# A change to a kernel

A Trainium2 kernel in raw Bass. Each change is traced through the code before it is run; then its result is given, and at the end why.

## The inputs

From the reference program:

~~~python
D_MODEL = 1024
BATCH = 1
SEQ = 256
DEPTH = 1
CHUNK = 64
D_MIX = D_MODEL
GM_GROUPS = 8
GM_GROUP_DIM = 64
GM_WIDTH = GM_GROUPS * GM_GROUP_DIM
GM_BLOCK = 128
DN_HEADS = 4
DN_HEAD_DIM = 128
DN_WIDTH = DN_HEADS * DN_HEAD_DIM
DN_CONV = 4
D_IN = 2 * GM_WIDTH + 4 * DN_WIDTH + 2 * DN_HEADS
D_FF = 2816
EPS = 1e-6
MEM_LEN = 256
FFN_RES_WEIGHT = 0.5
CONV_A_WIDTH = D_MODEL
CONV_A_K = 3
SSM_D_INNER = 2 * D_MODEL
SSM_HEAD_DIM = 64
SSM_HEADS = SSM_D_INNER // SSM_HEAD_DIM
SSM_GROUPS = 4
SSM_STATE = 128
SSM_CONV_K = 4
SSM_CHUNK = 128
SSM_CONV_CH = SSM_D_INNER + 2 * SSM_GROUPS * SSM_STATE
XATTN_HEADS = 4
XATTN_HEAD_DIM = D_MODEL // XATTN_HEADS
XATTN_SCALE = 1.0 / math.sqrt(XATTN_HEAD_DIM)
IN_SIZES = (CONV_A_WIDTH, CONV_A_WIDTH, CONV_A_WIDTH,
            SSM_D_INNER, SSM_CONV_CH, SSM_HEADS,
            D_MODEL, D_MODEL)
D_IN_PROJ = sum(IN_SIZES)
IN_SPLITS = tuple(int(v) for v in np.cumsum(IN_SIZES)[:-1])
_drawn_inputs = setup_inputs
def setup_inputs(seed=0):
    out = dict(first_inputs(seed))
    for name, value in second_inputs(seed + 1).items():
        if name != "x":
            out[name + "_2"] = value
    return out
def setup_inputs(seed=0):
    import zlib
    import numpy as np
    out = dict(_drawn_inputs(seed))
    spreads = {}
    factors = {'gm_ln_g': 2.677,
     'gm_ln_b': 6.944,
     'ffn1_norm_2': 5.396,
     'mix_norm_2': 2.768,
     'ssm_conv_b_2': 4.702,
     'ssm_d_2': 64.0,
     'ssm_norm_2': 19.15,
     'xattn_norm_2': 8.0,
     'mem_norm_2': 8.0,
     'ffn2_norm_2': 21.521,
     'final_norm_2': 7.933}
    for name, (base, spread) in spreads.items():
        noise = np.random.default_rng([zlib.crc32(name.encode()), seed]).standard_normal(out[name].shape)
        drawn = base * np.exp(spread * noise) if base else spread * noise
        out[name] = __import__('jax').numpy.asarray(drawn.astype(out[name].dtype))
    for name, factor in factors.items():
        out[name] = (out[name] * factor).astype(out[name].dtype)
    return out
~~~

## The kernel

This version passes the check below. Parts that the changes do not touch are left out, as marked.

~~~python
from contextlib import ExitStack
import numpy as np
import concourse.bass as bass
from concourse import mybir
F32 = mybir.dt.float32
F32R = mybir.dt.float32r
BF16 = mybir.dt.bfloat16
ALU = mybir.AluOpType
ACT = mybir.ActivationFunctionType
P = 128
T = 256
NT = T // P
D = 1024
KD = D // P
# ... lines 15 to 17 left out
NCH = DFF // CH
RING = 4
SLOT = 2048
EPS = 1e-6
GM_G, GM_C, GM_W = 8, 64, 512
H1, DH1 = 4, 128
TAPS1 = 4
CONV_A_K = 3
SSM_IN, SSM_HD, SSM_H, SSM_G, SSM_N = 2048, 64, 32, 4, 128
HPG = SSM_H // SSM_G
# ... lines 28 to 34 stand in the diff
        self.name, self.granules, self.g, self.n = name, granules, g, 512
def plan_stream():
    units, count = {}, [0]
    full = [(0, 1, 2, 3), (4, 5, 6, 7)]
    def add(name, granules=full):
        units[name] = Unit(name, granules, count[0])
        count[0] += len(granules)
    def add_ffn(f):
        for c in range(NCH):
            add(f"ffn{f}.up{c}")
        for half in range(2):
            add(f"ffn{f}.down{half}.0")
            add(f"ffn{f}.down{half}.1", [(8, 9, 10, 11), (12, 13, 14, 15)])
            add(f"ffn{f}.down{half}.2", [(16, 17, 18, 19), (20, 21)])
# ... lines 49 to 79 left out
def build(nc, w, out, row_scratch):
    units = plan_stream()
# ... lines 82 to 85 left out
        at = place[0]
        place[0] += size + 31 & ~31
        return nc.alloc_sbuf_tensor_at(name, shape, dt, offset=at)
    ident = sb("ident", [P, P])
    up_to = sb("up_to", [P, P])
    ones = sb("ones", [P, P])
    gain = sb("gain", [P, 7, KD])
# ... lines 93 to 104 left out
    sb_small = {
# ... lines 106 to 108 left out
        "ba_raw": sb("ba_raw", [P, KD, 8]),
        "ba_both": sb("ba_both", [P, KD, 2, 8], F32R),
# ... lines 111 to 114 left out
    m2_small = {
        "ssm_conv": sb("ssm_conv_w", [P, 24, SSM_CONV_K]),
        "ssm_bias": sb("ssm_bias", [P, 24]),
        "conv_a": sb("conv_a_w", [P, KD, CONV_A_K]),
# ... lines 119 to 122 left out
    mem_gain = sb("mem_gain", [P, KD])
    mem_ss = sb("mem_ss", [P, 2 * NT])[:, :]
    mem_r = sb("mem_r", [P, NT])[:, :]
    raw = sb("raw", [P, RING, SLOT])
    whi = sb("whi", [P, RING, SLOT], F32R)
    wlo = sb("wlo", [P, RING, SLOT], F32R)
    x = sb("x", [P, NT, D])
    xT = sb("xT", [P, KD, 2, T], F32R)
    xT_hi, xT_lo = xT[:, :, 0, :], xT[:, :, 1, :]
# ... lines 132 to 139 left out
    x_first = cell("x_first", 14, [P, KD, T])
# ... lines 141 to 144 left out
    work = nc.alloc_psum_tensor("work", [P, 4, 512], F32)
# ... lines 146 to 148 left out
    ident_loaded, params_loaded = sem("ident_loaded"), sem("params_loaded")
    raw_ready = [sem(f"raw_ready{s}") for s in range(RING)]
    hi_ready = sem("hi_ready")
    lo_even, lo_odd = sem("lo_even"), sem("lo_odd")
# ... lines 153 to 155 left out
    xhi_done, xlo_done = sem("xhi_done"), sem("xlo_done")
# ... lines 157 to 159 left out
    half_const = sem("half_const")
    silu_done, h_done = sem("silu_done"), sem("h_done")
    hidt_done, hidhi_done, hidlo_done = sem("hidt_done"), sem("hidhi_done"), sem("hidlo_done")
    final1_loaded = sem("final1_loaded")
    final_gained, gained_squared, x_rescaled = sem("final_gained"), sem("gained_squared"), sem("x_rescaled")
    out_stored = sem("out_stored")
    S = Signals(nc, ctx)
    block = ctx.enter_context(nc.Block())
    def wait(eng, s, value, it=None, per=0):
        eng.wait_ge(s, value if it is None else it * per + value)
    def wait_lo(eng, g, it=None):
        wait(eng, lo_odd if g % 2 else lo_even, g // 2 + 1 + FIRST_LO[g % 2], it, RING // 2)
    def wait_unit_done(eng, u, it=None):
        wait(eng, gran_done, u.g + len(u.granules), it, RING)
    def granule(buf, u, i):
        kts = u.granules[i]
        return buf[:, (u.g + i) % RING, 0:len(kts) * u.n].rearrange("p (k n) -> p k n", n=u.n)
    def pair(q):
        return [acc[:, 2 * q + t, :] for t in range(NT)]
    def load(sp, u, i, tile, it=None):
        g = u.g + i
        if g >= RING:
            wait_lo(sp, g - RING, it)
        kt0, n = u.granules[i][0] * u.n, len(u.granules[i]) * u.n
        sp.dma_start(raw[:, g % RING, 0:n], tile[:, kt0:kt0 + n]).then_inc(raw_ready[g % RING], 16)
# ... lines 185 to 192 stand in the diff
        act.activation(first_piece(whi, granule, kts), first_piece(raw, granule, kts), ACT.Copy).then_inc(signal, 1)
    def split_lo_first(eng, granule, kts, ready, signal):
        eng.wait_ge(*ready)
        eng.tensor_tensor(first_piece(wlo, granule, kts), first_piece(raw, granule, kts),
                          first_piece(whi, granule, kts).bitcast(F32), ALU.subtract).then_inc(signal, 1)
    def round_first(act, kt):
        act.activation(xT_hi[:, kt, :], x_first[:, kt, :], ACT.Copy, scale=gain[:, 0, kt:kt + 1]).then_inc(xhi_done, 1)
    def rest_first(dve, kt):
        dve.wait_ge(xhi_done, kt + 1)
        dve.scalar_tensor_tensor(out=xT_lo[:, kt, :], in0=x_first[:, kt, :], scalar=gain[:, 0, kt:kt + 1],
                                 in1=xT_hi[:, kt, :].bitcast(F32), op0=ALU.mult,
                                 op1=ALU.subtract).then_inc(xlo_done, 1)
    def split_hi(act, u, i, it=None):
        g = u.g + i
        wait(act, raw_ready[g % RING], 16 * (g // RING + 1), it, 16)
        if g >= RING:
            wait(act, gran_done, g - RING + 1, it, RING)
        act.activation(granule(whi, u, i), granule(raw, u, i), ACT.Copy).then_inc(hi_ready, 1)
    def split_lo(eng, u, i, it=None):
        g = u.g + i
        wait(eng, hi_ready, g + 1 + FIRST_HI, it, RING)
        eng.tensor_tensor(granule(wlo, u, i), granule(raw, u, i), granule(whi, u, i).bitcast(F32),
                          ALU.subtract).then_inc(lo_odd if g % 2 else lo_even, 1)
    def multiply(pe, u, i, xhi, xlo, banks, start, stop, it=None, after_k=None, k0=0):
        wait_lo(pe, u.g + i, it)
        hi, lo = granule(whi, u, i), granule(wlo, u, i)
        kts = u.granules[i]
        for j, kt in enumerate(kts):
            kt -= k0
            for t in range(NT):
                first, last = start and j == 0, stop and j == len(kts) - 1
                mm = triple(pe, banks[t][:, 0:u.n], xhi, xlo, kt, t, hi[:, j, :], lo[:, j, :], first, last)
            if after_k is not None and j in after_k:
                after_k[j]()
        mm.then_inc(gran_done, 1)
    def triple(pe, to, xhi, xlo, kt, t, hi, lo, first, last):
        tok = slice(t * P, (t + 1) * P)
        pe.matmul(to, xhi[:, kt, tok], hi, start=first, stop=False)
# ... lines 231 to 246 stand in the diff
        wait_lo(pe, u.g + i)
        hi, lo = granule(whi, u, i), granule(wlo, u, i)
        kts = u.granules[i]
        for t in range(NT):
            for j, kt in enumerate(kts):
                mm = triple(pe, banks[t], xhi, xlo, kt, t, hi[:, j, :], lo[:, j, :], False, j == len(kts) - 1)
            mm.then_inc(gran_done, 1)
    def transpose_x(pe, b, half):
# ... lines 255 to 258 left out
        for k in range(4):
            for t in range(NT):
# ... lines 261 to 263 left out
                tr = pe.transpose(bank[:, at:at + P], x[:, t, c:c + P], ident[:, :])
# ... lines 265 to 283 left out
    def round_xt(act, b, half):
        act.wait_ge(xt_done, 2 * (b - 1) + half + 1)
        for k in range(4):
            kt = 4 * half + k
            act.activation(xT_hi[:, kt, :], xt_tile(half, k), ACT.Copy,
                           scale=gain[:, b, kt:kt + 1]).then_inc(xhi_done, 1)
    def rest_xt(dve, b, half):
        for k in range(4):
            kt = 4 * half + k
            if k % 2 == 0:
                dve.wait_ge(xhi_done, 8 * b + kt + 2)
            st = dve.scalar_tensor_tensor(out=xT_lo[:, kt, :], in0=xt_tile(half, k),
                                          scalar=gain[:, b, kt:kt + 1],
                                          in1=xT_hi[:, kt, :].bitcast(F32), op0=ALU.mult, op1=ALU.subtract)
        st.then_inc(xlo_done, 1)
    def residual(dve, b, half, u, banks, alpha):
        residual_half(dve, b, half, u.g + len(u.granules), banks, alpha)
    def residual_half(dve, b, half, granules, banks, alpha):
# ... lines 302 to 305 left out
        for t in range(NT):
            c = slice(half * 512, (half + 1) * 512)
            st = dve.scalar_tensor_tensor(out=x[:, t, c], in0=banks[t], scalar=alpha, in1=x[:, t, c],
                                          op0=ALU.mult, op1=ALU.add)
        st.then_inc(resid_done, 1)
    def apply_final1(dve, half):
        c = slice(half * 512, (half + 1) * 512)
# ... lines 313 to 344 left out
        link(pool, pool.tensor_scalar(msg[:, :], msg[:, :], 1.0 / D, EPS, ALU.mult, ALU.add))
        link(pool, pool.tensor_tensor(rstd_both[:, :], msg[:, :], minus_half[:, 0:NT], ALU.pow))
        pool.tensor_tensor(rstd[:, :], rstd_both[:, :], rstd_final[:, :], ALU.mult).then_inc(rstd_ready, 1)
    TURNS = 3
    def ffn_loads(sp, f):
        up_tiles, down_tiles = w[f"t_ffn{f}_up"], w[f"t_ffn{f}_down"]
        def up(c, it=None):
            tile = up_tiles[c] if it is None else up_tiles[bass.ds(it * 2 + c, 1)].rearrange("a p n -> (a p) n")
# ... lines 353 to 368 stand in the diff
            up(0)
            up(1)
        with sp.Fori(0, 4) as it:
            up(2, it)
            up(3, it)
        up(10)
        for half in range(2):
            for j in range(3):
                for i in range(2):
                    load(sp, units[f"ffn{f}.down{half}.{j}"], i, down_tiles[half])
# ... lines 379 to 381 left out
    def ffn_hidden_t(pe, f, c, it=None):
        n = NCH * f + c
        wait(pe, h_done, 2 * (n + 1), it, 4)
        if n >= 2:
            wait(pe, hidlo_done, n - 1, it, 2)
        bank = work[:, c % 2, :]
        for kt in range(2):
            for t in range(NT):
                tr = pe.transpose(bank[:, kt * T + t * P:kt * T + (t + 1) * P],
                                  hidden[:, c % 2, t, kt * P:(kt + 1) * P], ident[:, :])
        tr.then_inc(hidt_done, 1)
    def ffn_tensor(pe, f):
        b = FFN_NORM[f]
        def up(c, it=None, halfway=None, after_k=None):
            n = NCH * f + c
            u = units[f"ffn{f}.up{c}"]
            if c >= 2:
                wait(pe, h_done, 2 * (n - 1), it, 4)
            multiply(pe, u, 0, xT_hi, xT_lo, ffn_banks(f, c), True, False, it, after_k)
            if halfway is not None:
                halfway()
            multiply(pe, u, 1, xT_hi, xT_lo, ffn_banks(f, c), False, True, it)
        def second_half():
            transpose_x(pe, b, 1)
        if f == 0:
            multiply_first(pe, units["ffn0.up0"], ffn_banks(0, 0))
            pe.wait_ge(ident_loaded, 16)
# ... lines 409 to 416 stand in the diff
        up(9, halfway=lambda: ffn_hidden_t(pe, f, 8))
        up(10, halfway=lambda: ffn_hidden_t(pe, f, 9))
        for half in range(2):
            banks = ffn_banks(f, NCH + half)
            if half == 0:
                pe.wait_ge(h_done, 2 * (NCH * f + 10))
            else:
                pe.wait_ge(h_done, 2 * (NCH * f + 11))
            for j in range(3):
                u = units[f"ffn{f}.down{half}.{j}"]
                if j == 2:
                    pe.wait_ge(hidlo_done, NCH * f + 11)
                elif half == 0 and j == 0:
                    pe.wait_ge(hidlo_done, NCH * f + 10)
                multiply(pe, u, 0, hid_hi, hid_lo, banks, j == 0, False)
                if half == 0 and j == 0:
                    ffn_hidden_t(pe, f, 10)
                if half == 1 and j == 0 and b + 1 != B_OUT:
                    transpose_x(pe, b + 1, 0)
                if f == 3 and half == 1 and j == 2:
                    multiply_by_token(pe, u, 1, hid_hi, hid_lo, banks)
                else:
                    multiply(pe, u, 1, hid_hi, hid_lo, banks, False, j == 2)
    def ffn_scalar(act, f, next_units):
        b = FFN_NORM[f]
        def silu(c, it=None):
            n = NCH * f + c
            wait_unit_done(act, units[f"ffn{f}.up{c}"], it)
            if n:
                wait(act, h_done, 2 * n, it, 4)
# ... lines 447 to 449 left out
        def round_hidden(c, it=None):
            n = NCH * f + c
            wait(act, hidt_done, n + 1, it, 2)
            at = slice(2 * c, 2 * c + 2) if it is None else bass.ds(it * 4 + 2 * c, 2)
            act.activation(hid_hi[:, at, :].rearrange("p k t -> p (k t)"), work[:, c % 2, :],
                           ACT.Copy).then_inc(hidhi_done, 1)
        def step(c, it=None):
            silu(c - 1, it)
            split_hi(act, units[f"ffn{f}.up{c + 1}"], 0, it)
            round_hidden(c - 1, it)
            split_hi(act, units[f"ffn{f}.up{c + 1}"], 1, it)
        if b:
# ... lines 462 to 468 stand in the diff
            square_x(act, 0, 1)
        act.wait_ge(rstd_ready, b + 1)
        if b == B_FFN2:
            rescale_x(act)
        step(1)
        step(2)
        with act.Fori(0, TURNS) as it:
# ... lines 476 to 478 left out
        down = [units[f"ffn{f}.down{half}.{j}"] for half in range(2) for j in range(3)] + next_units
        silu(9)
        split_hi(act, down[0], 0)
        round_hidden(9)
        split_hi(act, down[0], 1)
        silu(10)
        split_hi(act, down[1], 0)
        round_hidden(10)
        split_hi(act, down[1], 1)
        for j in (2, 3):
            split_hi(act, down[j], 0)
            split_hi(act, down[j], 1)
# ... lines 491 to 493 left out
        split_hi(act, down[4], 0)
        if b + 1 != B_OUT:
            round_xt(act, b + 1, 0)
        split_hi(act, down[4], 1)
        for u in down[5:]:
            split_hi(act, u, 0)
            split_hi(act, u, 1)
        if b + 1 != B_OUT:
            square_x(act, b + 1, 1)
    def ffn_vector(dve, f, next_units):
        b = FFN_NORM[f]
        def product(c, it=None):
            n = NCH * f + c
            if n >= 2:
                wait(dve, hidt_done, n - 1, it, 2)
            for t in range(NT):
                wait(dve, silu_done, 2 * n + t + 1, it, 4)
# ... lines 511 to 513 left out
        def rest_hidden(c, it=None):
            n = NCH * f + c
            wait(dve, hidhi_done, n + 1, it, 2)
            at = slice(2 * c, 2 * c + 2) if it is None else bass.ds(it * 4 + 2 * c, 2)
            flat = "p k t -> p (k t)"
            dve.tensor_tensor(hid_lo[:, at, :].rearrange(flat), work[:, c % 2, :],
                              hid_hi[:, at, :].rearrange(flat).bitcast(F32), ALU.subtract).then_inc(hidlo_done, 1)
        def step(c, it=None):
            product(c - 1, it)
            split_lo(dve, units[f"ffn{f}.up{c + 1}"], 0, it)
# ... lines 524 to 530 stand in the diff
            step(3, it)
            step(4, it)
        step(9)
        down = [units[f"ffn{f}.down{half}.{j}"] for half in range(2) for j in range(3)] + next_units
        product(9)
        split_lo(dve, down[0], 0)
        rest_hidden(9)
        product(10)
        split_lo(dve, down[1], 0)
        rest_hidden(10)
        split_lo(dve, down[2], 0)
        split_lo(dve, down[3], 0)
# ... lines 543 to 545 left out
        split_lo(dve, down[4], 0)
        if b + 1 != B_OUT:
            rest_xt(dve, b + 1, 0)
        for u in down[5:]:
            split_lo(dve, u, 0)
        if b + 1 != B_OUT:
            residual(dve, b + 1, 1, down[5], ffn_banks(f, NCH + 1), 0.5)
        if b + 1 == B_FFN2:
            apply_final1(dve, 1)
# ... lines 555 to 562 stand in the diff
        with pool.Fori(0, TURNS) as it:
            step(3, it)
            step(4, it)
        step(9)
        for half in range(2):
            for j in range(3):
                split_lo(pool, units[f"ffn{f}.down{half}.{j}"], 1)
        for u in next_units:
            split_lo(pool, u, 1)
# ... lines 572 to 633 left out
    def step(name):
        engine, n = STEP[name]
        steps_made[engine] += 1
        assert steps_made[engine] == n, f"{name} is out of order"
        return S[engine + "_steps"]
# ... lines 639 to 643 left out
    def dwait(dve, n=None):
        dve.wait_ge(S["dve_chain"], dve_count[0] if n is None else n)
# ... lines 646 to 660 left out
    def to_features(pe, src, n):
        for blk in range(4):
            for t in range(NT):
                tr = pe.transpose(work[:, n + blk // 2, (blk % 2) * T + t * P:(blk % 2) * T + (t + 1) * P],
                                  src[:, t, blk * P:(blk + 1) * P], ident[:, :])
        return tr
    def to_tokens(pe, src, n):
        for t in range(NT):
            for blk in range(4):
                tr = pe.transpose(work[:, n + t, blk * P:(blk + 1) * P], src[:, blk, t * P:(t + 1) * P],
                                  ident[:, :])
# ... lines 672 to 703 left out
    def m1_loads(sp):
        for j, name in enumerate(("k", "q", "v", "gv", "gu", "z")):
            for i in range(2):
                load(sp, units["m1." + name], i, w["t_m1_in"][(3, 2, 4, 1, 0, 5)[j]])
        for name in ("out_a", "out_b"):
            for i in range(2):
                load(sp, units["m1." + name], i, w["t_m1_out"][i])
    def narrow_product(pe, both, n):
        for kt in range(KD):
            mm = pe.matmul(work[0:2 * n, 3, :], both[:, kt, :, :].rearrange("p a n -> p (a n)"),
                           xT[:, kt, :, :].rearrange("p a t -> p (a t)"), start=kt == 0, stop=kt == KD - 1)
        mm.then_inc(S["narrow_product"], 1)
# ... lines 716 to 718 left out
    def narrow_tokens(pe, n, count, pick, dst):
        pe.wait_ge(S["narrow_copied"], count)
        for t in range(NT):
            for part in range(2):
                c = part * T + t * P
                mm = pe.matmul(dst(t), narrow_sum[0:2 * n, c:c + P], pick, start=part == 0, stop=part == 1)
        return mm
    def m1_banks(j):
        return pair((j + 1) % 2)
    def per_head(pe, t, lhsT, rhs, n):
        for h in range(H1):
            mm = pe.matmul(work[:, n, h * P:(h + 1) * P], lhsT(h), rhs(h), start=True, stop=True)
        return mm
    def level_products(pe, level, part):
        for t in range(NT):
            n = H1 * t
            if part == 0:
# ... lines 736 to 739 left out
                mm = per_head(pe, t, lambda h: lowT[:, n + h, :], lambda h: inv[:, n + h, :], 2 + t)
                mm.then_inc(S["corr_product"], 1)
            elif part == 1:
                pe.wait_ge(S["corr_ready"], NT * (level - 1) + t + 1)
                if level < LEVELS - 1:
                    mm = per_head(pe, t, lambda h: invT[:, n + h, :], lambda h: corr[:, n + h, :], 2 + t)
                    mm.then_inc(S["inv_product"], 1)
            elif level < LEVELS - 1:
                pe.wait_ge(S["inv_ready"], NT * level + t + 1)
                for h in range(H1):
                    tr = pe.transpose(work[:, 2 + t, h * P:(h + 1) * P], inv[:, n + h, :], ident[:, :])
                tr.then_inc(S["invT_product"], 1)
            else:
                mm = per_head(pe, t, lambda h: corr[:, n + h, :], lambda h: invT[:, n + h, :], 2 + t)
                mm.then_inc(S["invT_product"], 1)
    def level_updates(dve, level, part):
        mask = level_mask[:, level, :].rearrange("p (a b) -> p a b", a=1).broadcast_to([P, H1, P])
        for t in range(NT):
            n = slice(H1 * t, H1 * t + H1)
# ... lines 759 to 762 left out
            elif part == 1 and level < LEVELS - 1:
                dve.wait_ge(S["inv_product"], NT * (level - 1) + t + 1)
                dve.tensor_tensor(inv[:, n, :], inv[:, n, :], product, ALU.subtract).then_inc(S["inv_ready"], 1)
            elif part == 2 and level < LEVELS - 1:
                dve.wait_ge(S["invT_product"], NT * (level - 1) + t + 1)
                dve.tensor_copy(invT[:, n, :], product).then_inc(S["invT_ready"], 1)
            elif part == 2:
# ... lines 770 to 774 left out
    def m1_tensor(pe):
        at = {}
        def run(name, j, pre=None):
            if pre is not None:
                pre()
            u = units["m1." + name]
            for i in range(2):
                sides = {k: at[(name, i, k)] for k in range(4) if (name, i, k) in at}
                if name == "k":
                    pe.wait_ge(xlo_done, FIRST_XLO + 2 * B_MIX1 + i + 1)
                multiply(pe, u, i, xT_hi, xT_lo, m1_banks(j), i == 0, i == 1, None, sides)
# ... lines 786 to 797 left out
        def gram():
            pe.wait_ge(*once("k_tok_ready"))
            for t in range(NT):
                tok = slice(t * P, (t + 1) * P)
                mm = per_head(pe, t, lambda h: k_feat[:, h, tok], lambda h: k_feat[:, h, tok], 2 + t)
            mm.then_inc(step("gram_done"), 1)
# ... lines 804 to 817 left out
        def low_transposed():
            pe.wait_ge(S["low_ready"], NT)
            for n in range(S8):
                tr = pe.transpose(work[:, 2 + n // H1, (n % H1) * P:(n % H1 + 1) * P], low[:, n, :], ident[:, :])
# ... lines 822 to 825 left out
        def scores():
            pe.wait_ge(S["v_beta_ready"], NT)
            for t in range(NT):
                tok = slice(t * P, (t + 1) * P)
                mm = per_head(pe, t, lambda h: k_feat[:, h, tok], lambda h: q_feat[:, h, tok], t)
            mm.then_inc(step("scores_done"), 1)
# ... lines 832 to 834 left out
        def gm_mix():
# ... lines 836 to 838 left out
            for t in range(NT):
                for g in range(GM_G):
                    c = slice(g * GM_C, (g + 1) * GM_C)
                    mm = pe.matmul(work[:, t, c], gm_wT[:, g, :], gm_v[:, t, c], start=True, stop=True)
            mm.then_inc(step("gm_mixed"), 1)
# ... lines 844 to 846 left out
        tok1 = slice(P, 2 * P)
# ... lines 848 to 862 left out
        def chain3():
            pe.wait_ge(S["state_ready"], 2)
            for h in range(H1):
                c = slice(h * P, (h + 1) * P)
                pe.matmul(work[:, 2, c], invT[:, H1 + h, :], v_beta[:, 1, c], start=True, stop=False)
                mm = pe.matmul(work[:, 2, c], minus_wT[:, c], state1[:, c], start=False, stop=True)
            mm.then_inc(step("v_new1_product"), 1)
# ... lines 870 to 905 left out
        assert next(steps, None) is None
# ... lines 907 to 933 left out
    def m1_scalar(act):
        b = B_MIX1
        wt = lambda base: (lambda blk, tap: m1_conv[:, base + blk, tap:tap + 1])
        def evac(name, j, dst, func=ACT.Copy, signal=None):
            wait_unit_done(act, units["m1." + name])
            for t in range(NT):
                act.activation(dst[:, t, :], m1_banks(j)[t], func, scale=rstd[:, t:t + 1]).then_inc(signal, 1)
            act.wait_ge(signal, evac.counts.setdefault(id(signal), 0) + NT)
            evac.counts[id(signal)] += NT
            act.sem_inc(S["acc_read"], 1)
        evac.counts = {}
        def splits(name):
            split_hi(act, units["m1." + name], 0)
            split_hi(act, units["m1." + name], 1)
# ... lines 948 to 957 left out
        evac("k", 0, proj[:, 0, :, :], signal=S["proj_ready"])
# ... lines 959 to 963 left out
        split_hi(act, units["m1.v"], 0)
# ... lines 965 to 975 left out
        split_hi(act, units["m1.v"], 1)
# ... lines 977 to 982 left out
        evac("q", 1, proj[:, 1, :, :], signal=S["proj_ready"])
# ... lines 984 to 989 left out
        split_hi(act, units["m1.gv"], 0)
        act.wait_ge(*once("q_proj_t"))
        conv_first(act, 0, q_feat, TAPS1, wt(0))
        split_hi(act, units["m1.gv"], 1)
# ... lines 994 to 998 left out
        evac("v", 2, proj[:, 0, :, :], signal=S["proj_ready"])
        split_hi(act, units["m1.gu"], 0)
# ... lines 1001 to 1004 left out
        split_hi(act, units["m1.gu"], 1)
# ... lines 1006 to 1008 left out
        split_hi(act, units["m1.z"], 0)
# ... lines 1010 to 1020 left out
        split_hi(act, units["m1.z"], 1)
        evac("gu", 4, gm_u, ACT.Gelu_apprx_tanh, S["gm_u_ready"])
        split_hi(act, units["m1.out_a"], 0)
# ... lines 1024 to 1029 left out
        split_hi(act, units["m1.out_a"], 1)
# ... lines 1031 to 1045 left out
        split_hi(act, units["m1.out_b"], 0)
        split_hi(act, units["m1.out_b"], 1)
# ... lines 1048 to 1052 left out
        split_hi(act, u, 0)
        square_x(act, B_FFN1, 0)
        round_xt(act, B_FFN1, 0)
        split_hi(act, u, 1)
        square_x(act, B_FFN1, 1)
        act.dma_start(gfinal_row[:, :], w["r_final"][0:1, :].broadcast_to([P, D])).then_inc(final1_loaded, 16)
    def m1_vector(dve):
# ... lines 1060 to 1069 left out
        split_lo(dve, units["m1.q"], 0)
# ... lines 1071 to 1076 left out
        split_lo(dve, units["m1.v"], 0)
# ... lines 1078 to 1105 left out
        for t in range(NT):
            n = slice(H1 * t, H1 * t + H1)
# ... lines 1108 to 1131 left out
        eye = ident[:, :].rearrange("p (a b) -> p a b", a=1).broadcast_to([P, H1, P])
# ... lines 1133 to 1135 left out
        for t in range(NT):
            n = slice(H1 * t, H1 * t + H1)
            dlink(dve.tensor_tensor(inv[:, n, :], low[:, n, :], m0, ALU.mult))
        dwait(dve)
        for t in range(NT):
            n = slice(H1 * t, H1 * t + H1)
            dve.tensor_tensor(inv[:, n, :], eye, inv[:, n, :], ALU.subtract).then_inc(S["inv_ready"], 1)
        split_lo(dve, units["m1.gv"], 0)
        dve.wait_ge(*once("lowT_t"))
        for t in (1, 0):
            n = slice(H1 * t, H1 * t + H1)
# ... lines 1147 to 1152 left out
        for t in range(NT):
            n = slice(H1 * t, H1 * t + H1)
# ... lines 1155 to 1167 left out
        split_lo(dve, units["m1.gu"], 0)
# ... lines 1169 to 1193 left out
        for t in range(NT):
            n = slice(H1 * t, H1 * t + H1)
            dve.tensor_tensor(flat(attnT[:, n, :]), flat(attnT[:, n, :]), bank(t), ALU.mult).then_inc(S["attnT_ready"], 1)
        level_steps(1)
        split_lo(dve, units["m1.z"], 0)
# ... lines 1199 to 1205 left out
        split_lo(dve, units["m1.out_a"], 0)
# ... lines 1207 to 1221 left out
        for t in range(NT):
            for h in range(H1):
                n, c = H1 * t + h, slice(h * P, (h + 1) * P)
# ... lines 1225 to 1227 left out
        split_lo(dve, units["m1.out_b"], 0)
# ... lines 1229 to 1233 left out
        split_lo(dve, units["ffn1.up0"], 0)
# ... lines 1235 to 1237 left out
    def m1_pool(pool):
# ... lines 1239 to 1242 left out
        split_lo(pool, units["m1.q"], 1)
        split_lo(pool, units["m1.v"], 1)
# ... lines 1245 to 1254 left out
        split_lo(pool, units["m1.gv"], 1)
# ... lines 1256 to 1259 left out
        split_lo(pool, units["m1.gu"], 1)
# ... lines 1261 to 1286 left out
        split_lo(pool, units["m1.z"], 1)
# ... lines 1288 to 1295 left out
        split_lo(pool, units["m1.out_a"], 1)
# ... lines 1297 to 1313 left out
        split_lo(pool, units["m1.out_b"], 1)
        split_lo(pool, units["ffn1.up0"], 1)
# ... lines 1316 to 1326 left out
    yaT_hi = cell("yaT_hi", 15, [P, KD, T], F32R)
    yaT_lo = cell("yaT_lo", 17, [P, KD, T], F32R)
    mT_hi = cell("mT_hi", 15, [P, KD, T], F32R)
    mT_lo = cell("mT_lo", 17, [P, KD, T], F32R)
# ... lines 1331 to 1334 left out
    dt_both = cell("dt_both", 21, [P, KD, 2, SSM_H], F32R)
    dt_hi, dt_lo = dt_both[:, :, 0, :], dt_both[:, :, 1, :]
    dt_raw = cell("dt_raw", 21, [P, KD, SSM_H], plus=2048)
# ... lines 1338 to 1355 left out
    def await_read(eng, name):
        if name in READ_BY_VECTOR:
            eng.wait_ge(S["dve_read"], NT * (READ_BY_VECTOR.index(name) + 1))
        else:
            eng.wait_ge(S["act_read"], NT * (READ_BY_SCALAR.index(name) + 1))
# ... lines 1361 to 1364 left out
    def m2_loads(sp):
        for name, tile in (("B", 14), ("C", 15), ("x0", 10), ("x1", 11), ("x2", 12), ("x3", 13),
# ... lines 1367 to 1369 left out
            for i in range(2):
                load(sp, units["m2." + name], i, w["t_m2_in"][tile])
        for half in range(2):
            for i in range(2):
                load(sp, units[f"m2.oa{half}"], i, w["t_m2_oa"][half])
# ... lines 1375 to 1390 left out
    def m2_tensor(pe):
        at = {}
        def run(name):
            u = units["m2." + name]
            await_banks(pe, name)
            for i in range(2):
                sides = {k: at[(name, i, k)] for k in range(4) if (name, i, k) in at}
                if name == "B":
                    pe.wait_ge(xlo_done, FIRST_XLO + 2 * B_MIX2 + i + 1)
                multiply(pe, u, i, xT_hi, xT_lo, m2_banks(name), i == 0, i == 1, None, sides)
        def features(name, slot, before, signal):
            def go():
# ... lines 1403 to 1405 left out
                to_features(pe, proj[:, slot, :, :], 0).then_inc(S[signal], 1)
# ... lines 1407 to 1412 left out
        def decay_sums():
            pe.wait_ge(*once("la_ready"))
            pe.matmul(work[:, 3, 0:64], up_to[:, :], la, start=True, stop=True)
            mm = pe.matmul(work[:, 3, 64:128], ones[:, :], la, start=True, stop=True)
            for t in range(NT):
                mm = pe.matmul(work[0:SSM_H, 3, P + t * P:P + (t + 1) * P], la[:, t * SSM_H:(t + 1) * SSM_H],
                               up_to[:, :], start=True, stop=True)
            mm.then_inc(step("dt_sums"), 1)
        def cb_products():
# ... lines 1422 to 1424 left out
            for t in range(NT):
                tok = slice(t * P, (t + 1) * P)
                for g in range(SSM_G):
                    mm = pe.matmul(work[:, 2 + t, g * P:(g + 1) * P], B_feat[:, g, tok], C_feat[:, g, tok],
                                   start=True, stop=True)
            mm.then_inc(step("cb_done"), 1)
# ... lines 1431 to 1439 left out
        def y_head(g, t):
            for h in range(HPG):
                c = slice(h * SSM_HD, (h + 1) * SSM_HD)
                mm = pe.matmul(work[:, 2, c], mix[t][:, h, :], x_tok[g][:, t, c], start=True, stop=True)
# ... lines 1444 to 1509 left out
        def m_features(half):
# ... lines 1511 to 1515 left out
            for blk in range(4):
                c = half * HALF + blk * P
                for t in range(NT):
                    tr = pe.transpose(work[:, blk // 2, (blk % 2) * T + t * P:(blk % 2) * T + (t + 1) * P],
                                      gate_a[:, t, c:c + P], ident[:, :])
# ... lines 1521 to 1536 left out
        def mem_features(half):
# ... lines 1538 to 1542 left out
            for blk in range(4):
                c = half * HALF + blk * P
                for t in range(NT):
                    tr = pe.transpose(work[:, blk // 2, (blk % 2) * T + t * P:(blk % 2) * T + (t + 1) * P],
                                      mem[:, t, c:c + P], ident[:, :])
# ... lines 1548 to 1551 left out
    def m2_scalar(act):
# ... lines 1553 to 1558 left out
        def split(name, i):
            split_hi(act, units[name], i)
# ... lines 1561 to 1573 left out
        def act_conv(wait_value, dst, first, signal):
            act.wait_ge(S["ssm_conv"], wait_value)
            for blk in range(4):
                act.activation(dst[:, blk, :], conv_out[:, blk, :] , ACT.Silu,
                               bias=m_ssm_bias[:, first + blk:first + blk + 1]).then_inc(S[signal], 1)
# ... lines 1579 to 1773 left out
    def m2_vector(dve):
        wt = lambda first: (lambda blk, tap: m_ssm_conv[:, first + blk, tap:tap + 1])
        per_head = "p (h c) -> p h c"
        def ssm_conv(j, first):
# ... lines 1778 to 1780 left out
            elif j == 2:
                dve.wait_ge(S["C_act"], 4)
            elif j > 2:
# ... lines 1784 to 1787 left out
        def split(name, i=0):
            split_lo(dve, units[name], i)
# ... lines 1790 to 1795 left out
        for t in range(NT):
            c = slice(t * SSM_H, (t + 1) * SSM_H)
# ... lines 1798 to 1891 left out
        for half in range(2):
            wait_unit_done(dve, units[f"m2.oa{half}"])
            for t in range(NT):
                c = slice(half * HALF, (half + 1) * HALF)
# ... lines 1896 to 1903 left out
        for half in range(2):
            c = slice(half * HALF, (half + 1) * HALF)
# ... lines 1906 to 1962 left out
    def rest_a(dve, half):
        dve.wait_ge(S["ya_rounded2"], half + 1)
        k = slice(4 * half, 4 * half + 4)
# ... lines 1966 to 1975 left out
    def m_rest(dve, half):
        for j in range(2):
            dve.wait_ge(S["m_rounded"], 2 * half + j + 1)
            k = slice(4 * half + 2 * j, 4 * half + 2 * j + 2)
# ... lines 1980 to 1989 left out
    def m2_pool(pool):
        per_head = "p (h c) -> p h c"
        def split(name):
            split_lo(pool, units[name], 1)
# ... lines 1994 to 2013 left out
        for g, name in enumerate(("z2", "z3", "ga0", "ga1")):
            pool.wait_ge(S["y_squared"], g + 1)
            c = slice(NT * g, NT * (g + 1))
# ... lines 2017 to 2036 left out
    memT_hi = cell("memT_hi", 9, [P, KD, T], F32R)
    memT_lo = cell("memT_lo", 11, [P, KD, T], F32R)
    mem = cell("mem", 19, [P, NT, D])
    key_feat = cell("key_feat", 2, [P, KD, T])
    value = cell("value", 4, [P, NT, D])
    query_feat = cell("query_feat", 6, [P, KD, T])
# ... lines 2043 to 2045 left out
    attnT_hi = cell("attnT_hi", 9, [P, KD, T], F32R)
    attnT_lo = cell("attnT_lo", 11, [P, KD, T], F32R)
# ... lines 2048 to 2050 left out
    def xa_tensor(pe):
        def run(unit, name, xhi, xlo, at, waits=(None, None)):
# ... lines 2053 to 2058 left out
        def rows_features(name, slot, before, signal):
            def go():
# ... lines 2061 to 2063 left out
                to_features(pe, proj[:, slot, :, :], 0).then_inc(S[signal], 1)
            return go
        def scores(hp):
            def go():
# ... lines 2068 to 2071 left out
                for t in range(NT):
                    for h in range(2):
                        for k in range(2):
                            kt = 4 * hp + 2 * h + k
                            mm = pe.matmul(work[:, 2 + t, h * MEM:(h + 1) * MEM],
                                           query_feat[:, kt, t * P:(t + 1) * P], key_feat[:, kt, :],
                                           start=k == 0, stop=k == 1)
                mm.then_inc(S["scores2"], 1)
# ... lines 2080 to 2089 left out
        def weighted(hp):
            def go():
# ... lines 2092 to 2094 left out
                for t in range(NT):
                    for h in range(2):
                        for m in range(NT):
                            c = slice((2 * hp + h) * XDH, (2 * hp + h + 1) * XDH)
                            mm = pe.matmul(work[:, 2 + t, h * XDH:(h + 1) * XDH],
                                           probs_T[:, hp, 2 * h + m, t * P:(t + 1) * P], value[:, m, c],
                                           start=m == 0, stop=m == NT - 1)
                mm.then_inc(S["weighted"], 1)
            return go
        def attn_features(hp):
            def go():
# ... lines 2106 to 2110 left out
                for blk in range(4):
                    c = hp * HALF + blk * P
                    for t in range(NT):
                        tr = pe.transpose(work[:, blk // 2, (blk % 2) * T + t * P:(blk % 2) * T + (t + 1) * P],
                                          attn[:, t, c:c + P], ident[:, :])
# ... lines 2116 to 2123 left out
        def k0_features():
            pe.wait_ge(xlo_done, FIRST_XLO + 2 * B_XA + 1)
# ... lines 2126 to 2131 left out
        run("q0", "q0", xT_hi, xT_lo, {(0, 1): rows_features("k1", 1, [("key_feat_ready", 2)], "k_t")},
            ((xlo_done, FIRST_XLO + 2 * B_XA + 1), (xlo_done, FIRST_XLO + 2 * B_XA + 2)))
        run("q1", "q1", xT_hi, xT_lo, {(0, 1): rows_features("q0", 0, [("key_feat_ready", 4)], "q_t"),
# ... lines 2135 to 2148 left out
    def xa_scalar(act):
        def split(name, i):
            split_hi(act, units["xa." + name], i)
# ... lines 2152 to 2156 left out
        def features(signal, n, dst, at, ready):
            act.wait_ge(S[signal], n)
# ... lines 2159 to 2205 left out
        split_hi(act, u, 0)
        square_x(act, B_FFN3, 0)
        round_xt(act, B_FFN3, 0)
        split_hi(act, u, 1)
# ... lines 2210 to 2225 left out
    def xa_vector(dve):
        def split(name):
            split_lo(dve, units["xa." + name], 0)
        def maxima(hp):
            dve.wait_ge(S["scores2"], hp + 1)
            n = slice(4 * hp, 4 * hp + 4)
# ... lines 2232 to 2239 left out
        def sums(hp):
            dve.wait_ge(S["probs_ready"], 4 * (hp + 1))
            n = slice(4 * hp, 4 * hp + 4)
            dve.reciprocal(inv_sum[:, n], row_sum[:, n]).then_inc(S["inv_sum_ready"], 1)
        def rest(hp):
            for j in range(2):
                dve.wait_ge(S["attn_rounded"], 2 * hp + j + 1)
                k = slice(4 * hp + 2 * j, 4 * hp + 2 * j + 2)
# ... lines 2248 to 2265 left out
        split_lo(dve, units["ffn3.up0"], 0)
        rest_xt(dve, B_FFN3, 0)
        residual_half(dve, B_FFN3, 1, units["xa.o_b"].g + 2, pair(0), 1.0)
    def xa_pool(pool):
        for name in ("k1", "q0", "q1", "v0", "v1", "o_a", "o_b"):
            split_lo(pool, units["xa." + name], 1)
        split_lo(pool, units["ffn3.up0"], 1)
        reciprocal_rms(pool, B_FFN3)
    def everywhere(a, n):
        return a.rearrange("(o a) h -> o a h", o=1).broadcast_to([P, n, a.shape[-1]])
    PARAMS = [(up_to[:, :], w["c_up_to"]),
              (level_mask[:, :, :], w["c_levels"]), (ba_raw[:, :, :], w["p_ba"]), (m1_conv[:, :, :], w["p_m1_conv"]),
              (gm_bias[:, :], w["p_gm_bias"]), (gm_wT[:, :, :], w["p_gm_wT"]), (dn_gain[:, :], w["p_dn_gain"]),
              (gm_rows[:, :, :], everywhere(w["r_gm"], 2)), (dn_rows[:, :, :], everywhere(w["r_dn"], 2)),
              (m_ssm_conv[:, :, :], w["p_ssm_conv"]), (m_ssm_bias[:, :], w["p_ssm_bias"]),
              (m_conv_a[:, :, :], w["p_conv_a"]), (ssm_gain[:, :], w["p_ssm_gain"]),
# ... lines 2282 to 2325 stand in the diff
    def start_tensor(pe):
        pe.wait_ge(half_const, 2)
        for _ in range(RUN_IN):
            pe.matmul(work[:, 3, 0:P], ones[:, :], ones[:, :], start=True, stop=True)
    def load_x(eng, half):
        c = slice(half * 512, (half + 1) * 512)
        eng.dma_start(x[:, :, c], w["x"][0, :, c].rearrange("(t p) d -> p t d", p=P)).then_inc(x_loaded[half], 16)
    out_tile = cell("out_tile", 14, [P, NT, D])
    FRONT, BACK = slice(0, 512), slice(512, D)
# ... lines 2335 to 2384 left out
    def finish_sync(sp):
        for t in range(NT):
            sp.wait_ge(S["out_back"], t + 1)
            sp.dma_start(out[0, t * P:(t + 1) * P, BACK], out_tile[:, t, BACK]).then_inc(out_stored, 16)
        sp.wait_ge(out_stored, 16 * 2 * NT)
    @block.sync
    def _(sp):
        ffn_loads(sp, 0)
        m1_loads(sp)
        ffn_loads(sp, 1)
        ffn_loads(sp, 2)
        m2_loads(sp)
        ffn_loads(sp, 3)
        finish_sync(sp)
# ... lines 2399 to 2433 left out
    def _(pe):
        start_tensor(pe)
        for f in (0, 1, 2, 3):
# ... lines 2437 to 2439 left out
            elif f == 2:
# ... lines 2441 to 2443 left out
def constants():
# ... lines 2445 to 2447 left out
    return {
        "c_fold": fold.astype(np.float32),
        "c_ident": (i == j).astype(np.float32),
# ... lines 2451 to 2458 left out
def ffn_up_tiles(gate, up):
    both = np.stack([m.reshape(KD, P, NCH, CH) for m in (gate, up)], axis=3)
    return both.transpose(2, 1, 0, 3, 4).reshape(NCH, P, KD * 2 * CH)
def layout(a):
    out = {"x": a["x"], "mem": a["mem_2"]}
    out["t_x"] = a["x"][0].T.reshape(KD, P, T).transpose(1, 0, 2)
# ... lines 2465 to 2473 left out
    out["p_ba"] = a["w_in"][0][:, 6 * 512:].reshape(KD, P, 8).transpose(1, 0, 2)
# ... lines 2475 to 2485 left out
    out["p_dt"] = w_in[:, dt_at:dt_at + SSM_H].reshape(KD, P, SSM_H).transpose(1, 0, 2)
# ... lines 2487 to 2491 left out
    out["p_conv_a"] = a["conv_a_w_2"][0].reshape(CONV_A_K, KD, P).transpose(2, 1, 0)
# ... lines 2493 to 2511 left out
~~~

## The check

Each version is built for the chip and then run in the instruction-level simulator with its race detector on. The run must end, and the outputs must be finite and agree with the reference within bounds. A version can fail by a data race, a semaphore race, a deadlock, NaN or inf, wrong values, a read of memory that it has not written, or a refusal by the build. The simulator fills memory that was never written with NaN and refuses most reads of bytes that still belong to an earlier tile. The race detector takes semaphore waits and drains, with what follows from them, as order. Queue order serves between TensorE's matmuls and transposes, except in the row-tile case below; on another engine it does not order a compute instruction's write after an earlier compute instruction's read, whatever the distance. It also counts as data races, when nothing orders them, two engines on one PSUM bank and 32-partition quadrant, reads included; two matmuls from different row tiles of one tiling mode into one bank and quadrant; and two Pool instructions in which different Q7 cores both read or both write the same 16 partitions, the cores being counted from each operand's start partition. A wait on an engine's compute instruction covers its earlier compute instructions. Most reads of SBUF or PSUM bytes last written under another tensor's name are refused, padding included.

## Change 1, to the kernel above

~~~diff
--- before.py
+++ after.py
@@ -28,7 +28,7 @@
 SSM_CONV_K = 4
 XH, XDH, MEM = 4, 256, 256
 RUN_IN = 11
-FIRST_HI, FIRST_LO, FIRST_XLO = 4, (3, 1), 6
+FIRST_HI, FIRST_LO, FIRST_XLO = 7, (4, 3), 6
 SOLVE_LEVELS = [2 ** i for i in range(7)]
 class Unit:
     def __init__(self, name, granules, g):
@@ -185,8 +185,8 @@
     KT = 512
     def first_piece(buf, granule, kts):
         return buf[:, granule, kts[0] * KT:(kts[-1] + 1) * KT]
-    def load_first(sp, granule, kts, tile, signal):
-        at = 4 * granule * KT
+    def load_first(sp, granule, kts, tile, signal, at=None):
+        at = 4 * granule * KT if at is None else at
         sp.dma_start(first_piece(raw, granule, kts), tile[:, at + kts[0] * KT:at + (kts[-1] + 1) * KT]).then_inc(signal, 16)
     def split_hi_first(act, granule, kts, loaded, signal):
         act.wait_ge(loaded, 16)
@@ -231,16 +231,20 @@
         pe.matmul(to, xhi[:, kt, tok], lo, start=False, stop=False)
         return pe.matmul(to, xlo[:, kt, tok], hi, start=False, stop=last)
     def multiply_first(pe, u, banks):
+        toks = [slice(t * P, (t + 1) * P) for t in range(NT)]
         for kt in range(KD):
             i, j = divmod(kt, 4)
-            if kt < 4:
-                pe.wait_ge(lo_even, kt + 1)
-            elif kt in (4, 6):
-                pe.wait_ge(lo_odd, kt // 2 - 1)
+            hi, lo = granule(whi, u, i), granule(wlo, u, i)
+            pe.wait_ge(hi_ready, kt + 1)
+            pe.wait_ge(xhi_done, kt + 1)
+            for t in range(NT):
+                pe.matmul(banks[t], xT_hi[:, kt, toks[t]], hi[:, j, :], start=kt == 0, stop=False)
+            pe.wait_ge(lo_odd if i else lo_even, j + 1)
+            for t in range(NT):
+                pe.matmul(banks[t], xT_hi[:, kt, toks[t]], lo[:, j, :], start=False, stop=False)
             pe.wait_ge(xlo_done, kt + 1)
-            hi, lo = granule(whi, u, i), granule(wlo, u, i)
-            for t in range(NT):
-                mm = triple(pe, banks[t], xT_hi, xT_lo, kt, t, hi[:, j, :], lo[:, j, :], kt == 0, kt == KD - 1)
+            for t in range(NT):
+                mm = pe.matmul(banks[t], xT_lo[:, kt, toks[t]], hi[:, j, :], start=False, stop=kt == KD - 1)
             if j == 3:
                 mm.then_inc(gran_done, 1)
     def multiply_by_token(pe, u, i, xhi, xlo, banks):
@@ -353,16 +357,17 @@
             for i in range(2):
                 load(sp, units[f"ffn{f}.up{c}"], i, tile, it)
         if f == 0:
-            load_first(sp, 0, (0,), up_tiles[0], S["first_w0"])
-            load_first(sp, 0, (1,), up_tiles[0], S["first_w1"])
-            load_first(sp, 0, (2, 3), up_tiles[0], raw_ready[0])
-            load_x_first(sp, 2, (4, 8))
+            for kt in range(4):
+                load_first(sp, 0, (kt,), up_tiles[0], S[f"first_w{kt}"] if kt < 3 else raw_ready[0])
+            load_x_first(sp, 3, (4, 8))
             load_first(sp, 1, (0, 1), up_tiles[0], S["second_w"])
             load_first(sp, 1, (2, 3), up_tiles[0], raw_ready[1])
-            for i in range(2):
-                load(sp, units["ffn0.up1"], i, up_tiles[1])
+            load_first(sp, 2, (0, 1), up_tiles[1], S["third_w"], 0)
+            load_first(sp, 2, (2, 3), up_tiles[1], raw_ready[2], 0)
+            load(sp, units["ffn0.up1"], 1, up_tiles[1])
             for half in range(2):
                 load_x(sp, half)
+            sp.dma_start(ident[:, :], w["c_ident"]).then_inc(ident_loaded, 16)
             for dst, src in PARAMS:
                 sp.dma_start(dst, src).then_inc(params_loaded, 16)
         else:
@@ -409,8 +414,12 @@
         else:
             pe.wait_ge(xlo_done, FIRST_XLO + 2 * b + 1)
             up(0, after_k={2 if b == B_FFN2 else 1: second_half}, halfway=lambda: pe.wait_ge(xlo_done, FIRST_XLO + 2 * b + 2))
-        up(1, halfway=lambda: ffn_hidden_t(pe, f, 0))
-        up(2, halfway=lambda: ffn_hidden_t(pe, f, 1))
+        if f == 0:
+            up(1)
+            up(2, halfway=lambda: (ffn_hidden_t(pe, f, 0), ffn_hidden_t(pe, f, 1)))
+        else:
+            up(1, halfway=lambda: ffn_hidden_t(pe, f, 0))
+            up(2, halfway=lambda: ffn_hidden_t(pe, f, 1))
         with pe.Fori(0, TURNS) as it:
             up(3, it, halfway=lambda: ffn_hidden_t(pe, f, 2, it))
             up(4, it, halfway=lambda: ffn_hidden_t(pe, f, 3, it))
@@ -462,7 +471,8 @@
             round_xt(act, b, 1)
         if b == B_FFN2:
             square_gained(act, 1)
-        split_hi(act, units[f"ffn{f}.up1"], 0)
+        if b:
+            split_hi(act, units[f"ffn{f}.up1"], 0)
         split_hi(act, units[f"ffn{f}.up1"], 1)
         if b == 0:
             square_x(act, 0, 0)
@@ -524,7 +534,7 @@
             rest_hidden(c - 1, it)
         if b:
             rest_xt(dve, b, 1)
-        split_lo(dve, units[f"ffn{f}.up1"], 0)
+            split_lo(dve, units[f"ffn{f}.up1"], 0)
         step(1)
         step(2)
         with dve.Fori(0, TURNS) as it:
@@ -555,8 +565,10 @@
     def ffn_pool(pool, f, next_units):
         def step(c, it=None):
             split_lo(pool, units[f"ffn{f}.up{c + 1}"], 1, it)
-        step(0)
-        if f == 0:
+        if f:
+            step(0)
+        else:
+            wait_lo(pool, units["ffn0.up1"].g + 1)
             reciprocal_rms(pool, 0)
         step(1)
         step(2)
@@ -2282,44 +2294,35 @@
               (ssm_rows[:, :, :], everywhere(w["r_ssm"], 3)), (mem_gain[:, :], w["p_mem_gain"]),
               (fold[:, :], w["c_fold"])]
     def start_scalar(act):
+        load_x_first(act, 0, (0, 1))
         act.dma_start(gain[:, :, :], w["p_gains"]).then_inc(S["gains_loaded"], 16)
-        load_x_first(act, 0, (0, 2))
-        load_x_first(act, 1, (2, 4))
-        act.dma_start(ident[:, :], w["c_ident"]).then_inc(ident_loaded, 16)
+        load_x_first(act, 1, (1, 2))
+        load_x_first(act, 2, (2, 4))
         act.wait_ge(half_const, 2)
         alink(act.activation(junk[:, 0:NT * H1], minus_half[:, :], ACT.Copy))
         await_own(act)
-        split_hi_first(act, 0, (0,), S["first_w0"], hi_ready)
-        act.wait_ge(S["gains_loaded"], 16)
-        act.wait_ge(S["x_first0"], 16)
-        round_first(act, 0)
-        split_hi_first(act, 0, (1,), S["first_w1"], hi_ready)
-        round_first(act, 1)
-        split_hi_first(act, 0, (2,), raw_ready[0], hi_ready)
-        act.wait_ge(S["x_first1"], 16)
-        round_first(act, 2)
-        split_hi_first(act, 0, (3,), raw_ready[0], hi_ready)
-        round_first(act, 3)
-        act.wait_ge(S["x_first2"], 16)
-        split_hi_first(act, 1, (0, 1), S["second_w"], hi_ready)
-        round_first(act, 4)
-        round_first(act, 5)
-        split_hi_first(act, 1, (2, 3), raw_ready[1], hi_ready)
-        round_first(act, 6)
-        round_first(act, 7)
+        weights = (S["first_w0"], S["first_w1"], S["first_w2"], raw_ready[0],
+                   S["second_w"], S["second_w"], raw_ready[1], raw_ready[1])
+        for kt in range(KD):
+            split_hi_first(act, kt // 4, (kt % 4,), weights[kt], hi_ready)
+            if kt == 0:
+                act.wait_ge(S["gains_loaded"], 16)
+            act.wait_ge(S[f"x_first{X_PART[kt]}"], 16)
+            round_first(act, kt)
+        split_hi_first(act, 2, (0, 1), S["third_w"], hi_ready)
+        split_hi_first(act, 2, (2, 3), raw_ready[2], hi_ready)
+    X_PART = (0, 1, 2, 2, 3, 3, 3, 3)
     def start_vector(dve):
-        for kt in range(4):
-            split_lo_first(dve, 0, (kt,), (hi_ready, kt + 1), lo_even)
+        for kt in range(KD):
+            split_lo_first(dve, kt // 4, (kt % 4,), (hi_ready, kt + 1), lo_odd if kt // 4 else lo_even)
             rest_first(dve, kt)
-        split_lo_first(dve, 1, (0, 1), (hi_ready, 5), lo_odd)
-        for kt in (4, 5, 6, 7):
-            rest_first(dve, kt)
+        split_lo_first(dve, 2, (0, 1), (hi_ready, KD + 1), lo_even)
+        split_lo_first(dve, 2, (2, 3), (hi_ready, KD + 2), lo_even)
+        split_lo(dve, units["ffn0.up1"], 1)
     def start_pool(pool):
         pool.memset(ones[:, :], 1.0).then_inc(half_const, 1)
         pool.memset(minus_half[:, :], -0.5).then_inc(half_const, 1)
         pool.wait_ge(half_const, 2)
-        pool.wait_ge(lo_odd, 1)
-        split_lo_first(pool, 1, (2, 3), (hi_ready, 6), lo_odd)
     def load_x_first(eng, part, kts):
         c = slice(*kts)
         eng.dma_start(x_first[:, c, :], w["t_x"][:, c, :]).then_inc(S[f"x_first{part}"], 16)
~~~

### Trace

1. The hunks, in order.
- Constants: `FIRST_HI` 4 to 7, `FIRST_LO` (3, 1) to (4, 3). These offset waits on `hi_ready`, `lo_even`, `lo_odd`.
- `load_first`: optional source column `at`.
- `multiply_first`: per-kt waits on `hi_ready`, `xhi_done`, `lo_*`, `xlo_done`; the three products become three passes over both banks.
- `ffn_loads`: granule 0 in four pieces, granule 2 in two pieces (`third_w`, `raw_ready[2]`), x part 3, `ident` moved to the sync queue.
- `ffn_tensor`, f == 0: hidden transpose 0 moved into `up(2)`, ahead of transpose 1.
- `ffn_scalar`, `ffn_vector`: up1 granule 0 (g=2) only when b is nonzero.
- `ffn_pool`: `step(0)` dropped for f == 0, a `wait_lo` added.
- `start_scalar`, `start_vector`, `start_pool`: first splits rearranged; Pool makes none.

2. Does `hi_ready` agree with its constant? `start_scalar` increments it for kt 0..7 (8), then twice for slot 2 (10). `split_hi(act, units[f"ffn{f}.up1"], 1)` is g=3 and makes 11. `split_lo` waits g + 1 + 7 = 11 for g=3. For g=4 it waits 12, and scalar `step(1)` makes 12 there, then 13 for g=5. The count closes. Only the scalar engine increments it.

3. Does `lo_even` agree? Vector: kt 0..3 give 4, slot 2 gives 5 and 6. `wait_lo` for g=2 is 1 + 1 + 4 = 6. For g=0 it is 5, one more than granule 0 needs; the load of g=4 thus waits for the first half of granule 2. That half needs only `third_w`, loaded earlier on the sync queue with no wait, so the stricter value is harmless. g=4 gives 7 = 2 + 1 + 4.

4. Does `lo_odd` agree? Vector: kt 4..7 give 4, then `split_lo(dve, units["ffn0.up1"], 1)` gives 5. `wait_lo` for g=1 is 0 + 1 + 3 = 4, for g=3 it is 1 + 1 + 3 = 5. Pool then increments for g=5, expected at 6.
Can Pool's increment arrive before Vector's fifth and meet the wait for 5? Pool runs `wait_lo(pool, units["ffn0.up1"].g + 1)`, g=3, so it waits for 5 before `step(1)`. Pool's wait for `hi_ready` 13 comes after that. No mixing of increments is left.

5. Loads. Piece kt of granule 0 covers columns 512kt to 512kt+512; pieces 0..2 signal `first_w0`..`first_w2`, piece 3 signals `raw_ready[0]`. Each split waits for its own semaphore through `weights[kt]`: kt 4 and 5 wait `second_w`, kt 6 and 7 `raw_ready[1]`.
Slot 2 must hold up1, kts 0..3, which are columns 0..2047 of `up_tiles[1]`. With the old formula granule 2 would give at = 4096; the explicit 0 gives 0:1024 and 1024:2048. `0 if None` is not confused, since the test is `at is None`. Slot 3 comes from `load(sp, units["ffn0.up1"], 1, ...)`.
`raw_ready[2]` holds 16 after the second piece, so g=6 expects 32, as `16 * (g // RING + 1)` says. The g=6 load waits `lo_even` 6, after both pieces were read, so no later increment can meet the wait for 16.

6. x parts: (0,1), (1,2), (2,4) from the scalar queue, (4,8) from sync as part 3. `X_PART = (0, 1, 2, 2, 3, 3, 3, 3)` matches kt by kt. `X_PART` is bound after `def start_scalar` but within `build`; the function body reads it only when called. `gains_loaded` is waited at kt 0, before the first `round_first`. Vector reads `x_first` and `gain` after `xhi_done` kt+1, which follows those waits. How `S` makes a new name is left out; three names are added, and existing names of the same pattern are used in the same way.

7. `multiply_first`. kt=0: waits `hi_ready` 1 and `xhi_done` 1, two matmuls with start True, one per bank of `pair(0)`; then `lo_even` 1, two more; then `xlo_done` 1, two more. kt=4: `hi_ready` 5, `lo_odd` 1. kt=7: `hi_ready` 8, `lo_odd` 4, `xlo_done` 8, stop True on the last pass. Each bank sees start exactly once, first, so under the Trainium skill's PSUM page the rest accumulate on its set bits; the two groups are in different banks. All three products occur for every kt and t. `gran_done` rises at kt 3 and 7, reaching 2.
The first pass reads `whi` before any lo exists: those bytes are from the piece counted by `hi_ready` kt+1. Other pieces of that slot may be under write, at other bytes.

8. Reuse of slots. Scalar rewrites `whi` slot 0 for g=4 after `gran_done` 1. Vector's reads of slot 0 finished, since the tensor engine waited `lo_even` 4 before that increment. Slot 1 for g=5: `gran_done` 2, behind `lo_odd` 4. Slot 2 for g=6: `gran_done` 3, whose `multiply` waited `lo_even` 6. Slot 3 for g=7: `gran_done` 4, behind `lo_odd` 5.
Pool writes `wlo` slot 3 at g=7, last written by Vector. `hi_ready` for g=7 follows `gran_done` 4, so the write and the tensor reads are both past. For raw, the sync queue waits `wait_lo` of g-4, and each such Vector instruction had itself waited for the matching hi splits.

9. Start order: can Vector stall for ever? It ends `start_vector` waiting `hi_ready` 11. Scalar reaches `split_hi(up1, 1)` right after `start_scalar`, the intervening lines standing under `if b`; that split needs only `raw_ready[3]` 16. Then scalar squares x and waits `rstd_ready` 1. Pool waits `lo_odd` 5, given by Vector without needing `rstd_ready`, then runs `reciprocal_rms`. No cycle. `load_x` has no wait on the sync queue.

10. The transposes: is there a cycle in `up(2)`? It needs `h_done` 2 and `lo_even` 7. Scalar `step(1)`: `silu(0)` (`gran_done` 2), `split_hi(up2, 0)`, then `round_hidden(0)`, which waits `hidt_done` 1. Vector: `product(0)` gives `h_done` 2, `split_lo(up2, 0)` gives `lo_even` 7. The tensor engine does the first granule of `up(2)`, then transpose 0 gives `hidt_done` 1. Transpose 1 waits `h_done` 4: scalar passes `round_hidden(0)`, splits g=5 (`gran_done` 2 is met, `raw_ready[1]` 32 comes after `lo_odd` 4), and `silu(1)` needs `gran_done` 4, met since `up(1)` finished whole. Vector's `rest_hidden(0)` needs `hidhi_done` 1, then `product(1)` gives 4. Transpose 1 proceeds; granule 5 has Pool's lo from `hi_ready` 13. The chain ends.

11. PSUM there. Transposes use `work` banks 0 and 1. Before transpose 1 writes bank 1, scalar and Vector have read bank 0. The first granule of `up(2)` writes `pair(0)` after `h_done` 2, and silu and product of c=1 read the other pair. Transpose 2 in the loop keeps its wait for `hidlo_done` 1, and `product(2)` its wait for `hidt_done` 1.

12. `ident`: moved to the sync queue, same semaphore, and `pe.wait_ge(ident_loaded, 16)` stands after `multiply_first`, before the first transpose. Removing Pool's first split removes its waits too, but that write moved to Vector with a wait of its own (`hi_ready` 7 and 8).

13. Weighing: every count matches its constant, and the two exchanges of increments on `lo_odd` are ordered. The riskiest new access is the handover of `lo_odd` from Vector to Pool; `wait_lo(pool, units["ffn0.up1"].g + 1)` closes it. The transpose pair was followed to its end without a cycle. Among what stays unseen are the body of `Signals` and the order of the engine blocks. The forecast is a pass.

Verdict before the run: it passes the check (chance of passing: 90 in 100).

### Result

The version passed the check.

## Why change 1 passed

A near version failed with a data race:

~~~text
RaceCondition: Single-core race (core 0)
WRITE(raw_82) without proper synchronization with prior op WRITE(raw_82) that updates raw_ready0 to 32, but this WRITE only waited on raw_ready0 >= 16. Both are SDMA packets (numbered per (queue, engine) ring, over the whole run, in the order their producers registered them): prior is packets on HWDGE queue of SP (qSPDynamicHW) engines 0,1,2,3,4,5,6,7,8,9,10,11,12,13,14,15 (#29 on engine 0); current is packets on HWDGE queue of SP (qSPDynamicHW) engines 0,1,2,3,4,5,6,7,8,9,10,11,12,13,14,15 (#33 on engine 0): same ring (engine 0), but no packet from #29 up to (not including) #33 carries DMB or [cut]
[cut]
~~~

From that version to this one:

~~~diff
--- before.py
+++ after.py
@@ -169,5 +169,5 @@
         eng.wait_ge(s, value if it is None else it * per + value)
     def wait_lo(eng, g, it=None):
-        wait(eng, lo_odd if g % 2 else lo_even, g // 2 + 1 + (FIRST_LO[g % 2] if g else 3), it, RING // 2)
+        wait(eng, lo_odd if g % 2 else lo_even, g // 2 + 1 + FIRST_LO[g % 2], it, RING // 2)
     def wait_unit_done(eng, u, it=None):
         wait(eng, gran_done, u.g + len(u.granules), it, RING)
~~~

The easiest place to break was the reuse of raw slot 0 inside the loop. In ffn 0 the `load` of the first granule of `up(2, it)` always has u.g + i = 4, so its `wait_lo(sp, g - RING, it)` is `wait_lo(sp, 0, it)`, which adds it * 2. With `FIRST_LO` at (4, 3) the waits on `lo_even` are 5 on the first trip and 7 on the second.

Vector's increments are 4 for kt 0..3, then 5 and 6 for the two halves of granule 2, then 7 for granule 4. The second trip loads granule 8 over granule 4, so it needs 7.

The near version used offset 3 for g = 0. Its first trip waited for 4, which is enough, but its second waited for 6, which granule 2 supplies. That chain reaches back only to `raw_ready[0]` at 16. The message says this: the prior write takes raw_ready0 to 32 (granule 4), the current one waited only for >= 16. Packets #29 and #33 are four loads apart, which fits granules 4 and 8.

The rule, from the message and the Trainium skill's DMA page: a shared ring does not order two DMAs' writes of the same bytes; a completion semaphore does. `FIRST_LO[g % 2]` for every g supplies it.

On a chip. No chip run of this version is shown, and a pass in the simulator leaves that open.

The trace in hindsight. The forecast was right. One count is off: step 13 speaks of two exchanges of increments on `lo_odd`, while the change makes one, from Vector to Pool, which is the one that step 4 traced. The decision rested on the counts of steps 2 to 4 and the orders of steps 8 to 10.

Step 3 ran the wait for g = 0 only on its first trip, 5, and called the extra one "harmless"; on the second trip the same constant gives 7, exactly the value for granule 4's split. Step 8 states the rule for raw, that the sync queue waits `wait_lo` of g-4, without testing it with `it`. Step 13 named the `lo_odd` handover as riskiest, while the near run broke on `lo_even`.

Step 6 rests on how `S` makes names, which is left out, and step 13 names `Signals` and the block order as unseen; the pass settles these for the checker.

To carry over. When a change adds increments to a semaphore ahead of a loop, recompute each wait that takes an `it` term on the second trip too: an offset that is merely strict on trip one may be the only order against the previous load of that slot.
